# Start of the first feed-forward block: first weight block and first activation tiles loaded and split in halves, with a shorter matmul warm-up

A Trainium2 kernel in raw Bass, reviewed for correctness before it was run.

## The reference

~~~python
import math
import jax, jax.numpy as jnp
from jax import lax
import numpy as np
D_MODEL = 1024
BATCH = 1
SEQ = 512
DEPTH = 1
DEC_BATCH = 1
DEC_SEQ = 64
PAST_LEN = 512
CHUNK = 64
HEAD_DIM = 64
A_HEADS = 8
A_KV_HEADS = 2
A_GROUP = A_HEADS // A_KV_HEADS
WINDOW = 128
WIN_CHUNKS = WINDOW // CHUNK
B_HEADS = 4
D_FF = 2816
ROPE_THETA = 10000.0
RMS_EPS = 1e-6
Q_BLOCK = 128
A_Q_COLS = A_HEADS * HEAD_DIM
A_KV_COLS = A_KV_HEADS * HEAD_DIM
B_QK_COLS = 2 * B_HEADS * HEAD_DIM
B_V_COLS = B_HEADS * 2 * HEAD_DIM
IN_COLS = A_Q_COLS + 2 * A_KV_COLS + 2 * B_QK_COLS + B_V_COLS
MIX_WIDTH = A_Q_COLS + B_V_COLS
SCALE = HEAD_DIM ** -0.5
NEG = -1e30
kernel_name = "hybrid_swa_sink_diff_attn_macaron_step"
def rmsnorm(x, g):
    xf = x.astype(jnp.float32)
    y = xf * lax.rsqrt(jnp.mean(xf * xf, axis=-1, keepdims=True) + RMS_EPS)
    return (y * g.astype(jnp.float32)).astype(x.dtype)
def swiglu(x, wg, wu, wd):
    return (jax.nn.silu(x @ wg) * (x @ wu)) @ wd
def rope(x, pos):
    half = HEAD_DIM // 2
    inv = ROPE_THETA ** (-jnp.arange(half, dtype=jnp.float32) / half)
    ang = pos.astype(jnp.float32)[:, None] * inv[None, :]
    cos, sin = jnp.cos(ang)[:, None, :], jnp.sin(ang)[:, None, :]
    xf = x.astype(jnp.float32)
    x1, x2 = xf[..., :half], xf[..., half:]
    return jnp.concatenate([x1 * cos - x2 * sin, x2 * cos + x1 * sin], axis=-1).astype(x.dtype)
def sink_softmax(s, sink):
    m = jnp.maximum(jnp.max(s, axis=-1, keepdims=True), sink)
    p = jnp.exp(s - m)
    return p / (jnp.sum(p, axis=-1, keepdims=True) + jnp.exp(sink - m))
def swa_prompt(q, k, v, sinks):
    b, s = q.shape[:2]
    nc = s // CHUNK
    qc = q.reshape(b, nc, CHUNK, A_KV_HEADS, A_GROUP, HEAD_DIM)
    def band(t):
        tc = t.reshape(b, nc, CHUNK, A_KV_HEADS, HEAD_DIM)
        tp = jnp.pad(tc, ((0, 0), (WIN_CHUNKS, 0), (0, 0), (0, 0), (0, 0)))
        return jnp.concatenate([tp[:, j:j + nc] for j in range(WIN_CHUNKS + 1)], axis=2)
    kb, vb = band(k), band(v)
    key_chunk = jnp.arange(nc)[:, None] - WIN_CHUNKS + jnp.arange(WIN_CHUNKS + 1)[None, :]
    valid = jnp.repeat(key_chunk >= 0, CHUNK, axis=1)
    sc = jnp.einsum('bcqkgd,bcskd->bckgqs', qc, kb, preferred_element_type=jnp.float32) * SCALE
    sc = jnp.where(valid[None, :, None, None, None, :], sc, NEG)
    p = sink_softmax(sc, sinks.astype(jnp.float32).reshape(1, 1, A_KV_HEADS, A_GROUP, 1, 1))
    o = jnp.einsum('bckgqs,bcskd->bcqkgd', p.astype(v.dtype), vb)
    return o.reshape(b, s, A_Q_COLS)
def swa_sample(q, k_all, v_all, sinks):
    b, t = q.shape[:2]
    sc = jnp.einsum('btkgd,bskd->bkgts', q, k_all, preferred_element_type=jnp.float32) * SCALE
    p = sink_softmax(sc, sinks.astype(jnp.float32).reshape(1, A_KV_HEADS, A_GROUP, 1, 1))
    o = jnp.einsum('bkgts,bskd->btkgd', p.astype(v_all.dtype), v_all)
    return o.reshape(b, t, A_Q_COLS)
def diff_weights(sc, lam):
    p = jax.nn.softmax(sc, axis=-1)
    p = p.reshape(p.shape[0], B_HEADS, 2, p.shape[2], p.shape[3])
    return p[:, :, 0] - lam * p[:, :, 1]
def diff_prompt(q, k, v, lam):
    b, s = q.shape[:2]
    nq = s // Q_BLOCK
    qb = q.reshape(b, nq, Q_BLOCK, 2 * B_HEADS, HEAD_DIM).transpose(1, 0, 2, 3, 4)
    key_chunk = jnp.arange(s) // CHUNK
    def one_block(args):
        qblk, i = args
        q_chunk = (i * Q_BLOCK + jnp.arange(Q_BLOCK)) // CHUNK
        sc = jnp.einsum('bqnd,bsnd->bnqs', qblk, k, preferred_element_type=jnp.float32) * SCALE
        sc = jnp.where(key_chunk[None, :] <= q_chunk[:, None], sc, NEG)
        a = diff_weights(sc, lam)
        return jnp.einsum('bhqs,bshe->bqhe', a.astype(v.dtype), v)
    o = lax.map(one_block, (qb, jnp.arange(nq)))
    return o.transpose(1, 0, 2, 3, 4).reshape(b, s, B_HEADS, 2 * HEAD_DIM)
def diff_sample(q, k_all, v_all, lam):
    sc = jnp.einsum('btnd,bsnd->bnts', q, k_all, preferred_element_type=jnp.float32) * SCALE
    a = diff_weights(sc, lam)
    return jnp.einsum('bhts,bshe->bthe', a.astype(v_all.dtype), v_all)
def layer(x, pos, cache, lp, lam_init):
    (g_ffn1, w1g, w1u, w1d, g_mix, w_in, sinks, lq1, lk1, lq2, lk2,
     g_subln, w_out, g_ffn2, w2g, w2u, w2d) = lp
    b, s = x.shape[:2]
    h = x + 0.5 * swiglu(rmsnorm(x, g_ffn1), w1g, w1u, w1d)
    u = rmsnorm(h, g_mix)
    proj = u @ w_in
    cuts = [int(c) for c in np.cumsum([A_Q_COLS, A_KV_COLS, A_KV_COLS, B_QK_COLS, B_QK_COLS])]
    qa, ka, va, qb, kb, vb = jnp.split(proj, cuts, axis=-1)
    qa = rope(qa.reshape(b, s, A_HEADS, HEAD_DIM), pos).reshape(b, s, A_KV_HEADS, A_GROUP, HEAD_DIM)
    ka = rope(ka.reshape(b, s, A_KV_HEADS, HEAD_DIM), pos)
    va = va.reshape(b, s, A_KV_HEADS, HEAD_DIM)
    qb = rope(qb.reshape(b, s, 2 * B_HEADS, HEAD_DIM), pos)
    kb = rope(kb.reshape(b, s, 2 * B_HEADS, HEAD_DIM), pos)
    vb = vb.reshape(b, s, B_HEADS, 2 * HEAD_DIM)
    lq1f, lk1f = lq1.astype(jnp.float32), lk1.astype(jnp.float32)
    lq2f, lk2f = lq2.astype(jnp.float32), lk2.astype(jnp.float32)
    lam = jnp.exp(jnp.sum(lq1f * lk1f)) - jnp.exp(jnp.sum(lq2f * lk2f)) + lam_init
    if cache is None:
        oa = swa_prompt(qa, ka, va, sinks)
        ob = diff_prompt(qb, kb, vb, lam)
        keep = min(WINDOW, s)
        new = (ka[:, s - keep:], va[:, s - keep:], kb, vb)
    else:
        ca_k, ca_v, cb_k, cb_v = cache
        keep = ca_k.shape[1]
        ka_all = jnp.concatenate([ca_k, ka], axis=1)
        va_all = jnp.concatenate([ca_v, va], axis=1)
        oa = swa_sample(qa, ka_all, va_all, sinks)
        ob = diff_sample(qb, jnp.concatenate([cb_k, kb], axis=1), jnp.concatenate([cb_v, vb], axis=1), lam)
        new = (ka_all[:, -keep:], va_all[:, -keep:], kb, vb)
    ob = (rmsnorm(ob, g_subln) * (1.0 - lam_init)).reshape(b, s, B_V_COLS)
    h = h + jnp.concatenate([oa, ob], axis=-1) @ w_out
    h = h + 0.5 * swiglu(rmsnorm(h, g_ffn2), w2g, w2u, w2d)
    return h, new
def setup_inputs(seed: int = 0) -> dict:
    key = jax.random.key(seed)
    ks = jax.random.split(key, 24)
    nrm = jax.random.normal
    a_cache = min(WINDOW, PAST_LEN)
    return {
        "x_prompt": nrm(ks[0], (BATCH, SEQ, D_MODEL), jnp.float32),
        "x_sample": nrm(ks[1], (DEC_BATCH, DEC_SEQ, D_MODEL), jnp.float32),
        "cache_a_k": nrm(ks[2], (DEPTH, DEC_BATCH, a_cache, A_KV_HEADS, HEAD_DIM), jnp.float32),
        "cache_a_v": nrm(ks[3], (DEPTH, DEC_BATCH, a_cache, A_KV_HEADS, HEAD_DIM), jnp.float32),
        "cache_b_k": nrm(ks[4], (DEPTH, DEC_BATCH, PAST_LEN, 2 * B_HEADS, HEAD_DIM), jnp.float32),
        "cache_b_v": nrm(ks[5], (DEPTH, DEC_BATCH, PAST_LEN, B_HEADS, 2 * HEAD_DIM), jnp.float32),
        "ffn1_norm": 1.0 + 0.02 * nrm(ks[6], (DEPTH, D_MODEL), jnp.float32),
        "ffn1_w_gate": nrm(ks[7], (DEPTH, D_MODEL, D_FF), jnp.float32) * D_MODEL ** -0.5,
        "ffn1_w_up": nrm(ks[8], (DEPTH, D_MODEL, D_FF), jnp.float32) * D_MODEL ** -0.5,
        "ffn1_w_down": nrm(ks[9], (DEPTH, D_FF, D_MODEL), jnp.float32) * D_FF ** -0.5,
        "mix_norm": 1.0 + 0.02 * nrm(ks[10], (DEPTH, D_MODEL), jnp.float32),
        "w_in": nrm(ks[11], (DEPTH, D_MODEL, IN_COLS), jnp.float32) * D_MODEL ** -0.5,
        "attn_sinks": 0.5 * nrm(ks[12], (DEPTH, A_HEADS), jnp.float32),
        "lambda_q1": 0.1 * nrm(ks[13], (DEPTH, HEAD_DIM), jnp.float32),
        "lambda_k1": 0.1 * nrm(ks[14], (DEPTH, HEAD_DIM), jnp.float32),
        "lambda_q2": 0.1 * nrm(ks[15], (DEPTH, HEAD_DIM), jnp.float32),
        "lambda_k2": 0.1 * nrm(ks[16], (DEPTH, HEAD_DIM), jnp.float32),
        "subln_norm": 1.0 + 0.02 * nrm(ks[17], (DEPTH, 2 * HEAD_DIM), jnp.float32),
        "w_out": nrm(ks[18], (DEPTH, MIX_WIDTH, D_MODEL), jnp.float32) * MIX_WIDTH ** -0.5,
        "ffn2_norm": 1.0 + 0.02 * nrm(ks[19], (DEPTH, D_MODEL), jnp.float32),
        "ffn2_w_gate": nrm(ks[20], (DEPTH, D_MODEL, D_FF), jnp.float32) * D_MODEL ** -0.5,
        "ffn2_w_up": nrm(ks[21], (DEPTH, D_MODEL, D_FF), jnp.float32) * D_MODEL ** -0.5,
        "ffn2_w_down": nrm(ks[22], (DEPTH, D_FF, D_MODEL), jnp.float32) * D_FF ** -0.5,
        "final_norm": 1.0 + 0.02 * nrm(ks[23], (D_MODEL,), jnp.float32),
    }
def reference(x_prompt, x_sample, cache_a_k, cache_a_v, cache_b_k, cache_b_v,
              ffn1_norm, ffn1_w_gate, ffn1_w_up, ffn1_w_down, mix_norm, w_in, attn_sinks,
              lambda_q1, lambda_k1, lambda_q2, lambda_k2, subln_norm, w_out,
              ffn2_norm, ffn2_w_gate, ffn2_w_up, ffn2_w_down, final_norm):
    past = cache_b_k.shape[2]
    pos_p = jnp.arange(x_prompt.shape[1])
    pos_s = past + jnp.arange(x_sample.shape[1])
    hp, hs = x_prompt, x_sample
    new_p, new_s = [], []
    for l in range(DEPTH):
        lp = (ffn1_norm[l], ffn1_w_gate[l], ffn1_w_up[l], ffn1_w_down[l], mix_norm[l], w_in[l],
              attn_sinks[l], lambda_q1[l], lambda_k1[l], lambda_q2[l], lambda_k2[l], subln_norm[l],
              w_out[l], ffn2_norm[l], ffn2_w_gate[l], ffn2_w_up[l], ffn2_w_down[l])
        lam_init = 0.8 - 0.6 * math.exp(-0.3 * l)
        hp, sp = layer(hp, pos_p, None, lp, lam_init)
        hs, ss = layer(hs, pos_s, (cache_a_k[l], cache_a_v[l], cache_b_k[l], cache_b_v[l]), lp, lam_init)
        new_p.append(sp)
        new_s.append(ss)
    y_prompt = rmsnorm(hp, final_norm)
    y_sample = rmsnorm(hs, final_norm)
    new_a_k_prompt = jnp.stack([t[0] for t in new_p])
    new_a_v_prompt = jnp.stack([t[1] for t in new_p])
    new_b_k_prompt = jnp.stack([t[2] for t in new_p])
    new_b_v_prompt = jnp.stack([t[3] for t in new_p])
    new_a_k_sample = jnp.stack([t[0] for t in new_s])
    new_a_v_sample = jnp.stack([t[1] for t in new_s])
    new_b_k_sample = jnp.stack([t[2] for t in new_s])
    new_b_v_sample = jnp.stack([t[3] for t in new_s])
    return (y_prompt, y_sample, new_a_k_prompt, new_a_v_prompt, new_b_k_prompt, new_b_v_prompt,
            new_a_k_sample, new_a_v_sample, new_b_k_sample, new_b_v_sample)
_drawn_inputs = setup_inputs
def setup_inputs(seed=0):
    import zlib
    import numpy as np
    out = dict(_drawn_inputs(seed))
    spreads = {}
    factors = {'ffn1_norm': 5.35,
     'mix_norm': 2.901,
     'attn_sinks': 64.0,
     'lambda_k1': 3.125,
     'lambda_k2': 2.813,
     'subln_norm': 40.203,
     'ffn2_norm': 23.699,
     'final_norm': 24.406,
     'cache_b_k': 8.0,
     'cache_b_v': 8.0}
    for name, (base, spread) in spreads.items():
        noise = np.random.default_rng([zlib.crc32(name.encode()), seed]).standard_normal(out[name].shape)
        drawn = base * np.exp(spread * noise) if base else spread * noise
        out[name] = __import__('jax').numpy.asarray(drawn.astype(out[name].dtype))
    for name, factor in factors.items():
        out[name] = (out[name] * factor).astype(out[name].dtype)
    return out
~~~

## The kernel before

This version passed the check below.

Parts that the change does not touch are left out, as marked.

~~~python
import concourse.bass as bass
import numpy as np
from concourse import mybir
from contextlib import ExitStack
FP32 = mybir.dt.float32
FP32R = mybir.dt.float32r
ALU = mybir.AluOpType
ACT = mybir.ActivationFunctionType
AX = mybir.AxisListType
P = 128
D_MODEL, D_FF = 1024, 2816
SEQ, DEC = 512, 64
TOK = SEQ + DEC
HALF = TOK // 2
HALF_TILES = -(-HALF // 128)
CHUNK, HEAD = 64, 64
PAST, A_PAST = 512, 128
KD = D_MODEL // P
KF = D_FF // P
PLAIN = 5
PAIRED = 8
TAIL_FROM = 2 * PAIRED
TAIL = KF - TAIL_FROM
KH = KD // 2
PAIRS = 4
B_HEADS = 4
SEQ_TILES = SEQ // P
TOK_TILES = SEQ_TILES + 1
V_COLS = 640
V_HALF = V_COLS // 2
V_K = KD // 2
RAW_SLOTS, BIG_SLOTS = 3, 2
RAW_SMALL, RAW_BIG = 1280, 1536
RAW_WIDTH = 4608
PART = KH * P
PARTS = 7
H_TILES = PAIRED // 2 * PARTS // 2
X_AT = H_TILES - KD
EPS = 1e-6
NEG = -1e30
SCALE = HEAD ** -0.5
LAM_INIT = 0.2
BANK = 512
TILES = ["ka", "qa0", "qa1", "qa2", "qa3"] + [f"{n}b{h}" for h in range(B_HEADS) for n in "kq"]
LEAD = 2
FILL_START = (0, 6)
FILL = ((3, 0), (0, 0), (2, 0), (3, 0), (1, 4), (1, 0), (1, 0), (1, 0), (3, 0), (0, 3), (1, 0), (0, 0), (1, 0), (0, 3), (3, 0), (1, 1), (0, 3), (2, 1), (2, 0), (3, 3), (0, 2), (0, 2), (4, 2), (0, 5), (3, 0), (1, 2), (3, 2), (4, 2), (2, 0), (3, 1), (0, 0), (2, 2), (3, 0), (0, 1), (3, 0), (1, 1), (2, 1), (1, 3), (4, 0), (3, 9))
ACT_SPLITS = (5, 0, 4, 0, 0, 0, 2, 1, 3, 0, 3, 0, 7, 2, 0, 7)
DVE_SPLITS = (8, 17, 8, 6, 8, 0, 4, 2, 4, 10, 8, 0, 9, 9, 9, 21)
ACT_ROOTS = (1, 0, 0, 0)
DVE_ROOTS = (1, 1, 1, 0)
ROOT_ROUNDS = (1, 1, 1, 6)
HEAD_ROUNDS = (2, 4, 3, 7)
EARLY_FIRST = 2
SCORES_FIRST = (2, 5, 8, 12, 15, 16, 17, 18, 19, 21, 24, 29, 31)
V_BLOCKS = 4
ACT_LATE = (2, 5, 6, 11, 14, 16, 18, 26, 29, 32, 33)
PERIODS = [("st", f) for f in range(PLAIN, PAIRED + 1)] + [("sd", 0, e) for e in range(KH)]
PERIODS += [("st", f) for f in range(PAIRED + 1, TAIL_FROM + 1)] + [("sd", 1, e) for e in range(KH)]
PERIODS += [("st", f) for f in range(TAIL_FROM + 1, KF)] + [("sd", 2, e) for e in range(KH - 1)]
N_PERIODS = len(PERIODS)
PERIOD_AT = {k: p for p, k in enumerate(PERIODS)}
BRIDGE = PERIOD_AT[("sd", 2, 0)]
SDS = sum(k[0] == "sd" for k in PERIODS)
ORDER = [KD - 2] + list(range(KD - 2)) + [KD - 1]
FINISHED = {BRIDGE: (0,), BRIDGE + 1: (1, 2), BRIDGE + 2: (3, 4)}
DOWN_SPLIT = 4
LATE = 2048
def k_tiles(p):
    return TAIL // 2 if p >= BRIDGE else KH
def period_key(ffn, p):
    return (PERIODS[p][0], ffn, *PERIODS[p][1:])
FIRST_TILES = 2
FIRST_BLOCKS = [("qk", b) for b in range(FIRST_TILES)] + [("v", c) for c in range(V_BLOCKS)]
def make_counts():
    loads, groups, units, split_after, landing, room = {}, {}, {}, [], {}, {}
    at = [0, 0, 0]
    run, landed = [None, 0, []], [0] * (RAW_SLOTS + BIG_SLOTS)
    def place(key, n_groups, n_units):
        kind = {"st": "big", "sd": "big", "dn": "dn"}.get(key[0], "small")
        if kind == "dn":
            room[key] = split_after[loads[("dn", key[1], KD - 2) if key[2] == KD - 1 else ("st", key[1], PLAIN)]]
        else:
            if run[0] != kind:
                run[:] = [kind, at[0] - 1, []]
            n_slots = BIG_SLOTS if kind == "big" else RAW_SLOTS
            slot = len(run[2]) % n_slots + (RAW_SLOTS if kind == "big" else 0)
            former = run[2][-n_slots] if len(run[2]) >= n_slots else run[1]
            landed[slot] += 16
            landing[key] = slot, landed[slot]
            if key == ("qk", 0):
                former = loads[("sd", 0, 2, KH - 3)]
            room[key] = split_after[former] if former >= 0 else 0
            run[2].append(at[0])
        loads[key], groups[key], units[key] = at
        at[0] += 1
        at[1] += n_groups
        at[2] += n_units
        split_after.append(at[1])
    for ffn in range(2):
        for f in range(PLAIN):
            place(("gu", ffn, f, 0), 1, 1)
            place(("gu", ffn, f, 1), 1, 1)
        for p in range(N_PERIODS):
            if p == BRIDGE:
                place(("dn", ffn, KD - 2), 2, 1)
            elif p == BRIDGE + 1:
                place(("dn", ffn, KD - 1), 2, 0)
            place(period_key(ffn, p), 4, PARTS)
        units[("dn", ffn, KD - 1)] = at[2]
        at[2] += 1
        if ffn == 0:
            for key in FIRST_BLOCKS:
                place(key, 1, 1)
            for b in range(FIRST_TILES, len(TILES)):
                place(("qk", b), 1, 1)
            for half in ("oa", "ob"):
                for p in range(KH):
                    place((half, p), 1, 1)
    return loads, groups, units, landing, room
LOAD, GROUP, UNIT, LANDING, ROOM = make_counts()
FFN1_UNITS = UNIT[("qk", 0)]
def raw_at(key):
    slot = LANDING[key][0]
    return RAW_SMALL * slot if slot < RAW_SLOTS else RAW_BIG * (slot - RAW_SLOTS)
H_EVENTS = [("B", 1), ("A", 1), ("A", 3), ("B", 3)]
H_EVENTS += [(e, f) for f in range(PLAIN, KF - 1, 2) for e in "BA"]
# ... lines 128 to 130 left out
B11, B21, B22, Q5, Q7, Q6, Q4 = 4, 5, 6, 0, 1, 2, 3
def pair_slot(f, slot):
    if f < TAIL_FROM:
        return PARTS * (f % PAIRED // 2) + slot
    return (PARTS + 1) * ((f - TAIL_FROM) // 2) + slot + (slot >= B21)
SPLIT_X, SPLIT_Y, SPLIT_Z = 0, 2176, 1024
SPLIT_LAST = 2560
GENERIC = FIRST_BLOCKS + [("qk", b) for b in range(FIRST_TILES, len(TILES))]
GENERIC += [(half, p) for half in ("oa", "ob") for p in range(KH)] + [("gu", 1, 0, 0), ("gu", 1, 0, 1), ("gu", 1, 1, 0)]
THREE_FROM = len(FIRST_BLOCKS)
def split_base(key):
    kind = key[0]
    if kind == "gu":
        return (SPLIT_LAST, SPLIT_Z, SPLIT_X)[(2 * key[2] + key[3]) % 3]
    if kind in ("oa", "ob") or kind == "qk" and key[1] >= FIRST_TILES:
        return (SPLIT_X, SPLIT_Y, SPLIT_Z)[(GENERIC.index(key) - THREE_FROM) % 3]
    return (SPLIT_X, SPLIT_Y)[key[-1] % 2]
def split_free(key):
    kind = key[0]
    if kind == "gu":
        _, ffn, f, part = key
        n = 2 * f + part
        if n >= 3:
            return UNIT[("gu", ffn, (n - 3) // 2, (n - 3) % 2)] + 1
        if not ffn:
            return 0
    if kind == "v":
        return UNIT[("v" if key[1] >= 2 else "qk", key[1] % 2 if key[1] < 4 else 0)] + 1
    if kind == "qk" and key[1] < FIRST_TILES:
        return UNIT[("sd", 0, 2, KH - 2)] + (2, PARTS)[key[1]]
    n = GENERIC.index(key) - THREE_FROM
    return UNIT[GENERIC[THREE_FROM + n - 3] if n >= 3 else ("v", (2, 3, 2)[n])] + 1
def two_on(key):
    return GENERIC[GENERIC.index(key) + 2]
FILLERS = [(b, k) for b in range(len(TILES) + KH) for k in range(KD)]
LAST_FILLER = len(TILES) + KH
OA_FROM, OB_FROM = len(TILES) * KD, len(FILLERS)
FILLERS += [(LAST_FILLER, k) for k in range(KH)]
def block_width(key):
    if key[0] == "v":
        return V_K * V_HALF
    return KD * P
WARM_UP = 30
SPREAD_AT = 2
Y_GP = 2
def make_schedule():
    units, rounds = [], []
    for t in range(PAIRS):
        units += [("A", t, 0), ("A", t, 1), ("As", t, 0)]
    for h in range(B_HEADS):
        units += [("Bs", h, 0)] + [("B", h, i) for i in range(SEQ_TILES)] + [("L", h, 0)]
    events, done = [], [0]
    def step():
        heads = sum(e[0] == "L" for e in events)
        pairs = sum(e[0] == "O" and rounds[e[1]] in ends_a for e in events)
        if done[0] >= min(len(FILLERS) - 1, OB_FROM + heads):
            return False
        if done[0] >= OA_FROM and pairs < 2 * PAIRS:
# ... lines 189 to 201 left out
    scored = [n for n, u in enumerate(units) if u[0] != "L"]
    ends_a = [(n, 1 if i == 1 else 0) for n, (kind, _, i) in enumerate(units) if (kind, i) == ("A", 1) or kind == "As"]
    score(0)
    fill(FILL_START[0])
# ... lines 206 to 238 left out
UNITS, ROUNDS, EVENTS = make_schedule()
# ... lines 240 to 279 left out
ACT_EVENTS = with_late_scores(with_roots(with_splits(ACT_SPLITS), ACT_ROOTS), ACT_LATE)
DVE_EVENTS = with_roots(with_splits(DVE_SPLITS), DVE_ROOTS)
# ... lines 282 to 284 left out
def hybrid_step(nc, a, o):
    stack = ExitStack()
    with stack:
        def sb(name, shape, dt=FP32, where=stack):
            return where.enter_context(nc.sbuf_tensor(name, shape, dt))
        def sem(name):
            return stack.enter_context(nc.semaphore(name))
# ... lines 292 to 343 left out
            small = am("small", [P, 16 + 4 + 1 + 4 * HEAD])
            ident2 = am("ident2", [P, DEC])
            diag = am("diag", [P, DEC])
            st = am("st", [P, 2, 8, 4])
            ss_o = am("ss_o", [P, 7, 2, 8])
            inv_sum = am("inv_sum", [P, 2, TOK_TILES, 2])
            lam = am("lam", [P, 27])
            mix_lo = am("mix_lo", [P, KD, TOK], FP32R)
        turned, rope_x = ssq, sq
        sink_p = small[:, 0:16].rearrange("p (t n) -> p t n", t=PAIRS)
        sink_s = small[:, 16:20]
        gsub = small[:, 20:21]
        lvec = small[:, 21:21 + 4 * HEAD].rearrange("p (n d) -> p n d", n=4)
        acc = stack.enter_context(nc.psum_tensor("acc", [P, 8, BANK], FP32))
        NORM_BANK, FINAL_BANK, SPREAD_BANK, COPY_BANK = 6, 0, 2, 4
        x_in = [sem(f"x_in{i}") for i in range(KD // 2)]
        gains_in = sem("gains_in")
        consts_in = sem("consts_in")
        ident_in = sem("ident_in")
        col_done = sem("col_done")
        diag_ready = sem("diag_ready")
        spread = sem("spread")
        cache_in = sem("cache_in")
        raw_in = [sem(f"raw_in{s}") for s in range(RAW_SLOTS + BIG_SLOTS)]
        down_in = sem("down_in")
        parts_in = [sem(f"parts_in{s}") for s in range(BIG_SLOTS)]
        raw_sum = [sem(f"raw_sum{s}") for s in range(BIG_SLOTS)]
        hi_ready = sem("hi_ready")
        split_ready = sem("split_ready")
        block_used = sem("block_used")
        sum_ready = sem("sum_ready")
# ... lines 375 to 444 left out
        T_BANK, O_BANK = 6, 7
        OUT_BANK = (2, 0, 4, 6, 0, 2, 4, 6)
        V_BANK = [2, 3, 0, 4, 5]
        V_SUM_BANK, TOK_SUM_BANK = 4, 2
        A_BANK, B_BANK, C_BANK = (0, 4), (1, 5), (2, 6)
        PRODUCTS = ((A_BANK, 0, B11), (C_BANK, 3, Q5), (A_BANK, 4, Q6), (B_BANK, 1, B21), (A_BANK, 5, Q7),
# ... lines 451 to 488 left out
        DOWN_BANK = (3, 7)
# ... lines 490 to 533 left out
        def _(sp):
            def load_block(key, src, width):
                if ROOM[key]:
                    sp.wait_ge(split_ready, ROOM[key])
                sp.dma_start(raw[:, raw_at(key):raw_at(key) + width], src).then_inc(raw_in[LANDING[key][0]], 16)
            def load_gate_up(ffn, f, part):
                load_block(("gu", ffn, f, part), a[("w1gu", "w2gu")[ffn]][f, :, part, :], KD * P)
            def load_parts(ffn, p):
                slot = LANDING[period_key(ffn, p)][0] - RAW_SLOTS
                n = width(p)
                sp.dma_start(loaded_sums[slot][:, 0:2 * n], period_weights(ffn, p)[:, 3 * n:5 * n]).then_inc(parts_in[slot], 16)
            def load_down(ffn, d):
                sp.wait_ge(split_ready, ROOM[("dn", ffn, d)])
                src = a[("w1d", "w2d")[ffn]][d - (KD - 2)]
                sp.dma_start(down_raw[0], src[:, 0:DOWN_SPLIT * P]).then_inc(down_in, 16)
                sp.dma_start(down_raw[1], src[:, DOWN_SPLIT * P:TAIL * P]).then_inc(down_in, 16)
            def load_ffn(ffn):
                for f in range(PLAIN):
                    if ffn or f >= 2:
                        load_gate_up(ffn, f, 0)
                        load_gate_up(ffn, f, 1)
                    elif f == 1:
                        load_gate_up(ffn, f, 1)
                    if f == 2:
                        load_parts(ffn, 0)
                for p in range(N_PERIODS):
                    if p == BRIDGE - 2:
                        load_down(ffn, KD - 2)
                    elif p == BRIDGE + 2:
                        load_down(ffn, KD - 1)
                    load_block(period_key(ffn, p), period_weights(ffn, p)[:, 0:3 * width(p)], 3 * width(p))
                    if p == 1:
                        sp.wait_ge(c_ready, KH * (ffn + 1))
                    if p:
                        load_parts(ffn, p)
            sp.dma_start(gains[:], a["gains"]).then_inc(gains_in, 16)
            for i in range(KD // 2):
                sp.dma_start(res[:, 2 * i:2 * i + 2, :], a["x"][:, 2 * i:2 * i + 2, :]).then_inc(x_in[i], 16)
                if i == 0:
                    load_gate_up(0, 0, 0)
            load_gate_up(0, 0, 1)
            load_gate_up(0, 1, 0)
            sp.dma_start(ident[:], a["ident"]).then_inc(ident_in, 16)
            load_ffn(0)
            def load_first(key):
                if key[0] == "v":
                    load_block(key, a["w_v"][key[1]], V_K * V_HALF)
                else:
                    load_block(key, a["w_qk"][key[1]], KD * P)
            for key in FIRST_BLOCKS[0:3]:
                load_first(key)
            sp.wait_ge(block_used, FFN1_UNITS)
            sp.dma_start(trig[:], a["trig"]).then_inc(consts_in, 16)
            sp.dma_start(small[:], a["small"]).then_inc(consts_in, 16)
            for key in FIRST_BLOCKS[3:]:
# ... lines 589 to 621 left out
            for t in range(2):
                tok = slice(t * HALF, (t + 1) * HALF)
                for d in range(Y_GP, KD, 2):
                    sp.wait_ge(y_ready, (KD - Y_GP) * t + d - Y_GP + 2)
                    sp.dma_start(o["y"][:, d:d + 2, tok], res[:, d:d + 2, tok]).then_inc(y_stored, 16)
                    if d == KD - 4:
                        sp.wait_ge(y_gp, Y_GP * (t + 1))
                        sp.dma_start(o["y"][:, 0:Y_GP, tok], res[:, 0:Y_GP, tok]).then_inc(y_stored, 16)
            sp.wait_ge(y_stored, 16 * 2 * (1 + (KD - Y_GP) // 2))
            sp.wait_ge(kv_stored, KV_STORES)
# ... lines 632 to 635 left out
        def _(pe):
            def block_ready(key):
                pe.wait_ge(split_ready, GROUP[key] + 1)
            def feature_products(bank, base, k_in_block, hi, lo, k, first, last, token_halves=(0, 1)):
                col = base + k_in_block * P
                for n, (w_part, x_part) in enumerate(((w_hi, hi), (w_hi, lo), (w_lo, hi))):
# ... lines 642 to 659 left out
            def gate_up_block(ffn, f, part, steps=range(KD)):
                key = ("gu", ffn, f, part)
                bank = 4 * (f % 2) + 2 * part
                if steps[0] == 0:
                    block_ready(key)
                    if f >= 2:
                        pe.wait_ge((g_out, u_out)[part], KF * ffn + f - 1)
                    elif ffn and f == 0:
                        pe.wait_ge(res_ready, DOWNS + KD - 3 + part)
                    elif f == 1 and part == 1:
                        pe.wait_ge(r_ready, NORMS_BEFORE[ffn] + 1)
                for k in steps:
                    if f == 0 and part == 0:
                        pe.wait_ge(u_ready, norms_u(2 * ffn) + k + 1)
                    if f == 0 and (part, k) == (1, KD - 2 + (ffn == 0)):
                        token_sums(2 * ffn, NORM_BANK)
                    if f == 1 and part == 0 and k == SPREAD_AT:
                        spread_roots(2 * ffn, NORM_BANK)
                    m = feature_products(bank, split_base(key), k, h_hi, h_lo, X_AT + k, k == 0, k == KD - 1)
                    if f == PLAIN - 1 and part == 1 and k == 0:
                        m.then_inc(x0_free, 1)
                if steps[-1] == KD - 1:
                    m.then_inc(block_used, 1)
            def wait_period_banks(ffn, p, n):
                if n not in (P1, P5, P2):
                    return
                if p < 2:
                    pe.wait_ge(u_out, KF * ffn + PLAIN + p - 1)
                    return
                former = PERIODS[p - 2]
                if former[0] == "st":
                    if n == P1:
                        pe.wait_ge(c21_out, st_count(ffn, former[1]) + 1)
                    else:
# ... lines 694 to 696 left out
            def period_products(ffn, p):
                key = period_key(ffn, p)
                group, snaps = GROUP[key], 4 * (N_PERIODS * ffn + p)
                for n, (banks, c, slot) in enumerate(PRODUCTS):
                    pe.wait_ge(split_ready, group + {P1: 1, P5: 2, P6: 3, P2: 1, P7: 2, P3: 3, P4: 4}[n])
                    wait_period_banks(ffn, p, n)
                    if n in (P6, P7, P3, P4):
# ... lines 704 to 735 left out
            def wait_down(ffn, d, k):
                key = ("dn", ffn, d)
                if k in (0, DOWN_SPLIT):
                    pe.wait_ge(split_ready, GROUP[key] + 1 + (k > 0))
                if d == KD - 2:
                    pe.wait_ge(h_ready, h_count(ffn, *(("A", KF - 5), ("A", KF - 5), ("A", KF - 3), ("A", KF - 3),
# ... lines 742 to 1009 left out
        def _(act):
            def hi_cols(cols, src, key, n_used):
                act.wait_ge(raw_in[LANDING[key][0]], LANDING[key][1])
                if n_used:
                    act.wait_ge(block_used, n_used)
                nc.scalar.activation(cols, src, ACT.Copy).then_inc(hi_ready, 1)
            def hi_block(key):
                base, width = split_base(key), block_width(key)
                hi_cols(w_hi[:, base:base + width], raw[:, raw_at(key):raw_at(key) + width], key, split_free(key))
# ... lines 1019 to 1022 left out
            def hi_loaded_sums(ffn, p):
                slot, count = LANDING[period_key(ffn, p)]
                act.wait_ge(raw_sum[slot - RAW_SLOTS], count)
                act.wait_ge(block_used, former_used(ffn, p, P7))
                nc.scalar.activation(parts_of(w_hi, P5, P7 - P5, p), loaded_of(ffn, p), ACT.Copy).then_inc(hi_ready, 1)
            def hi_sums(ffn, p):
                act.wait_ge(sum_ready, 2 * (N_PERIODS * ffn + p) + 2)
                act.wait_ge(block_used, former_used(ffn, p, P3))
                nc.scalar.activation(parts_of(w_hi, P6, P3 - P6, p), w_sum[:, :, 0:width(p)], ACT.Copy).then_inc(hi_ready, 1)
            def hi_a1(ffn, p):
                hi_cols(parts_of(w_hi, P1, P2 - P1, p), raw_of(ffn, p)[:, 1:3, :], period_key(ffn, p),
                        former_used(ffn, p, P2))
            def hi_a22(ffn, p):
                hi_cols(slots_of(w_hi)[:, P4, 0:width(p)], raw_of(ffn, p)[:, 0, :], period_key(ffn, p),
                        former_used(ffn, p, P4))
            def hi_down(ffn, d, part):
                act.wait_ge(down_in, 32 * (2 * ffn + d - (KD - 2) + 1))
                act.wait_ge(block_used, UNIT[("st", ffn, KF - 1)] + ((DOWN_SPLIT, TAIL)[part] if d == KD - 2 else PARTS))
                nc.scalar.activation(down_cols(down_halves(d)[0], d, part), down_src(part), ACT.Copy).then_inc(hi_ready, 1)
            def square(d):
                if d >= 2:
                    act.wait_ge(ssq_added, d - 1)
                nc.scalar.activation((sq, up)[d % 2][:], res[:, d, :], ACT.Square).then_inc(sq_ready, 1)
            def rms(norm, bank):
                act.wait_ge(sum_done, norm + 1)
                nc.scalar.activation(r_col[:, 0, 0:SEQ_TILES], acc[:, bank, 0:SEQ_TILES], ACT.Sqrt,
                                     scale=1.0 / D_MODEL, bias=eps[:, 0:1])
                nc.scalar.activation(r_col[0:DEC, 0, SEQ_TILES:TOK_TILES], acc[0:DEC, bank, SEQ_TILES:TOK_TILES],
                                     ACT.Sqrt, scale=1.0 / D_MODEL, bias=eps[0:DEC, 0:1]).then_inc(rms_done, 1)
            def row_of_roots(norm, bank):
                act.wait_ge(spread, norm + 1)
                nc.scalar.activation(rrow[:, :].rearrange("p (t n) -> p t n", t=2), acc[:, bank:bank + 2, 0:HALF],
                                     ACT.Copy).then_inc(r_ready, 1)
            def u_hi_part(norm, d):
                nc.scalar.activation((u_hi[:, d, :] if norm == 1 else h_hi[:, X_AT + d, :]), res[:, d, :], ACT.Copy,
                                     scale=gains[:, norm, d:d + 1]).then_inc(uhi_ready, 1)
            act.wait_ge(gains_in, 16)
            act.wait_ge(set_up, 3)
            nc.scalar.activation(rrow[:, 0:1], eps[:], ACT.Copy)
            for d in range(KD):
                act.wait_ge(x_in[d // 2], 16)
                u_hi_part(0, d)
                if d == 0 or d == KD - 1:
                    hi_block(("gu", 0, 0, min(d, 1)))
                if d % 2 and d > 1:
                    square(d // 2 - 1)
            for d in range(3, KD):
                square(d)
            def silu(ffn_no, f):
                act.wait_ge(g_out, KF * ffn_no + f + 1)
                nc.scalar.activation(gate[:], gate[:], ACT.Silu).then_inc(silu_done, 1)
            def pair_hi_b(ffn_no, f):
                act.wait_ge(h_full, KF * ffn_no + f + 1)
                if f == 3:
                    act.wait_ge(x0_free, ffn_no + 1)
                elif f in (PAIRED + 1, 2 * PAIRED + 1):
                    act.wait_ge(block_used, UNIT[("sd", ffn_no, f // PAIRED - 1, KH - 1)] + PARTS)
                at = pair_slot(f, B21)
                nc.scalar.activation(pair_hi[:, at:at + 2, :], side[:, 6:8, :], ACT.Copy).then_inc(hhi_ready, 1)
            def pair_hi_a(ffn_no, f):
                act.wait_ge(q_ready, KF // 2 * ffn_no + f // 2 + 1)
                at, n = pair_slot(f, Q5), a_parts(f)
                nc.scalar.activation(pair_hi[:, at:at + n, :], side[:, 0:n, :], ACT.Copy).then_inc(hhi_ready, 1)
            def pair_hi_e(ffn_no, f):
                act.wait_ge(h_full, KF * ffn_no + f + 1)
                at = pair_slot(f, B11)
                nc.scalar.activation(pair_hi[:, at:at + 2, :], side[:, 4:6, :], ACT.Copy).then_inc(hhi_ready, 1)
            def comb_hi(ffn_no, j):
                act.wait_ge(comb_ready, KH * ffn_no + j + 1)
                b = comb[:, j % 2]
                nc.scalar.activation(c_hi[:, j, 0, :], b[:, 0, :], ACT.Copy)
                nc.scalar.activation(c_hi[:, j, 1:PARTS, :], b[:, 2:PARTS + 1, :], ACT.Copy).then_inc(chi_ready, 1)
            def plain_gate_up(ffn_no, f):
                if f == 0:
                    hi_block(("gu", ffn_no, 1, 0))
                    rms(2 * ffn_no, NORM_BANK)
                if f + 1 < PLAIN:
                    if f == 0:
                        hi_block(("gu", ffn_no, 1, 1))
                        hi_block(("gu", ffn_no, 2, 0))
                        row_of_roots(2 * ffn_no, NORM_BANK)
                        silu(ffn_no, f)
# ... lines 1105 to 1186 left out
            def late_period(ffn_no, p):
# ... lines 1188 to 1208 left out
                if not last:
                    hi_loaded_sums(ffn_no, p + 1)
                    hi_sums(ffn_no, p + 1)
            def residual_next(norm, d, count):
                act.wait_ge(res_ready, count + d + 1)
                act.wait_ge(ssq_added, KD * norm + d)
                u_hi_part(norm, d)
                nc.scalar.activation(sq[:], res[:, d, :], ACT.Square).then_inc(sq_ready, 1)
            def wait_finished(ffn_no, i):
                d = ORDER[i]
# ... lines 1219 to 1230 left out
            def next_square(ffn_no, i):
# ... lines 1232 to 1235 left out
                else:
                    act.wait_ge(ssq_added, KD * norm + i - 1)
                nc.scalar.activation((sq, h_even)[i % 2], res[:, ORDER[i], :], ACT.Square).then_inc(sq_ready, 1)
            def ffn(ffn_no):
                for f in range(PLAIN):
# ... lines 1241 to 1326 left out
            def outputs(r):
# ... lines 1328 to 1331 left out
                if kind[0] == "B":
                    act.wait_ge(o_done, r + 1)
                    if kind == "Bs":
                        if t >= 2:
                            act.wait_ge(ob_turned, t - 1)
                        nc.scalar.activation(o_b[0:DEC, t % 2, SEQ_TILES, :], acc[0:DEC, O_BANK, 0:P],
                                             ACT.Copy).then_inc(o_copied, 1)
                    else:
                        nc.scalar.activation(o_b[:, t % 2, 0:SEQ_TILES, :],
                                             acc[:, O_BANK, :].rearrange("p (t n) -> p t n", t=SEQ_TILES),
                                             ACT.Copy).then_inc(o_copied, 1)
                    act.wait_ge(o_copied, copy_count[n])
                    if t:
# ... lines 1345 to 1387 left out
            for t in range(2):
                tok = slice(t * HALF, (t + 1) * HALF)
                act.wait_ge(res_ready, DOWNS_BEFORE[1] + DOWNS + t)
                if t == 0:
                    act.wait_ge(ssq_added, 4 * KD - 1)
                nc.scalar.activation(sq[:, tok], res[:, KD - 1, tok], ACT.Square).then_inc(last_sq, 1)
                act.wait_ge(sum_done, SUMS_BEFORE[3] + 1 + t)
                full = HALF_TILES - 1
# ... lines 1396 to 1400 left out
                act.wait_ge(spread, 4 + 2 * t)
                nc.scalar.activation(rrow[:, tok], acc[:, COPY_BANK + t, 0:HALF], ACT.Copy).then_inc(final_r, 1)
        @block.vector
        def _(dve):
            chain = [0]
            def then(ins):
                chain[0] += 1
                ins.then_inc(dv, 1)
                dve.wait_ge(dv, chain[0])
            def lo_cols(cols, src, hi, group):
                dve.wait_ge(hi_ready, group + 1)
                return nc.vector.tensor_tensor(cols, src, hi.bitcast(FP32), ALU.subtract).then_inc(split_ready, 1)
            def lo_block(key):
                base, width = split_base(key), block_width(key)
                lo_cols(w_lo[:, base:base + width], raw[:, raw_at(key):raw_at(key) + width],
# ... lines 1416 to 1419 left out
            def lo_loaded_sums(ffn, p):
                lo_cols(parts_of(w_lo, P5, P7 - P5, p), loaded_of(ffn, p), parts_of(w_hi, P5, P7 - P5, p),
                        GROUP[period_key(ffn, p)] + 1)
            def lo_sums(ffn, p):
                lo_cols(parts_of(w_lo, P6, P3 - P6, p), w_sum[:, :, 0:width(p)], parts_of(w_hi, P6, P3 - P6, p),
                        GROUP[period_key(ffn, p)] + 2)
            def lo_a22(ffn, p):
                cols = slots_of(w_lo)[:, P4, 0:width(p)]
                lo_cols(cols, raw_of(ffn, p)[:, 0, :], slots_of(w_hi)[:, P4, 0:width(p)], GROUP[period_key(ffn, p)] + 3)
            def lo_down(ffn, d, part):
                hi, lo = down_halves(d)
                lo_cols(down_cols(lo, d, part), down_src(part), down_cols(hi, d, part), GROUP[("dn", ffn, d)] + part)
            def weight_sums(ffn, p):
                key = period_key(ffn, p)
                made = 2 * (N_PERIODS * ffn + p)
                slot, count = LANDING[key]
                dve.wait_ge(raw_sum[slot - RAW_SLOTS], count)
                dve.wait_ge(raw_in[slot], count)
                if p == 0:
                    dve.wait_ge(c_ready, KH * (ffn + 1))
                else:
                    dve.wait_ge(split_ready, GROUP[period_key(ffn, p - 1)] + 3)
                blocks, loaded, n = raw_of(ffn, p), loaded_of(ffn, p), width(p)
                nc.vector.tensor_tensor(w_sum[:, 0, 0:n], loaded[:, 0, :], blocks[:, 1, :], ALU.add).then_inc(sum_ready, 1)
                dve.wait_ge(sum_ready, made + 1)
                nc.vector.tensor_tensor(w_sum[:, 1, 0:n], w_sum[:, 0, 0:n], blocks[:, 2, :], ALU.add).then_inc(sum_ready, 1)
            def u_lo_part(norm, d):
                hi, lo = (u_hi[:, d, :], u_lo[:, d, :]) if norm == 1 else (h_hi[:, X_AT + d, :], h_lo[:, X_AT + d, :])
                nc.vector.scalar_tensor_tensor(out=lo, in0=res[:, d, :], scalar=gains[:, norm, d:d + 1],
                                               in1=hi.bitcast(FP32), op0=ALU.mult,
                                               op1=ALU.subtract).then_inc(u_ready, 1)
            nc.vector.memset(ones[:], 1.0).then_inc(set_up, 1)
            nc.vector.memset(eps[:], EPS).then_inc(set_up, 1)
            nc.vector.memset(r_col[:], 1.0).then_inc(set_up, 1)
            dve.wait_ge(gains_in, 16)
            for d in range(KD):
                dve.wait_ge(uhi_ready, d + 1)
                u_lo_part(0, d)
                if d == 0 or d == KD - 1:
                    lo_block(("gu", 0, 0, min(d, 1)))
            dve.wait_ge(sq_ready, 2)
            nc.vector.tensor_tensor(ssq[:], sq[:], up[:], ALU.add).then_inc(ssq_added, 2)
            for d in range(2, KD):
                dve.wait_ge(sq_ready, d + 1)
                dve.wait_ge(ssq_added, d)
                nc.vector.tensor_tensor(ssq[:], ssq[:], (sq, up)[d % 2][:], ALU.add).then_inc(ssq_added, 1)
            def halves(t):
                return t.rearrange("p (t n) -> p t n", t=2)
            def gate_out(ffn_no, f):
                dve.wait_ge(block_used, UNIT[("gu", ffn_no, f, 0)] + 1)
                if f:
                    dve.wait_ge(h_full, KF * ffn_no + f)
                bank = 4 * (f % 2)
                nc.vector.tensor_tensor(halves(gate[:, :]), acc[:, bank:bank + 2, 0:HALF], halves(rrow[:, :]),
                                        ALU.mult).then_inc(g_out, 1)
            def up_out(ffn_no, f):
                dve.wait_ge(block_used, UNIT[("gu", ffn_no, f, 1)] + 1)
                if f:
                    wait_up_free(dve, ffn_no, f - 1)
# ... lines 1479 to 1861 left out
            def heads_back(n):
# ... lines 1863 to 1868 left out
                nc.vector.scalar_tensor_tensor(out=mix_lo[:, PAIRS + h, SEQ:TOK], in0=acc[:, bank + 1, 0:DEC],
                                               scalar=lam[:, 6:7], in1=mix_hi[:, PAIRS + h, SEQ:TOK].bitcast(FP32),
                                               op0=ALU.mult, op1=ALU.subtract).then_inc(mix_ready, 1)
            def half_output(p, half):
                if half:
                    dve.wait_ge(block_used, UNIT[("oa", p)] + 1)
# ... lines 1875 to 1913 left out
            def last_output(t):
                tok = slice(t * HALF, (t + 1) * HALF)
                dve.wait_ge(last_half, t + 1)
                nc.vector.scalar_tensor_tensor(out=res[:, KD - 1, tok], in0=acc[:, DOWN_BANK[t], 0:HALF], scalar=0.5,
                                               in1=res[:, KD - 1, tok], op0=ALU.mult, op1=ALU.add).then_inc(res_ready, 1)
            def last_roots(t):
                full = HALF_TILES - 1
# ... lines 1921 to 1949 left out
        def _(gp):
# ... lines 1951 to 1973 left out
            def add_weights(ffn):
                for p in range(N_PERIODS):
                    key = period_key(ffn, p)
                    slot, count = LANDING[key]
                    gp.wait_ge(parts_in[slot - RAW_SLOTS], count)
                    n = 2 * width(p)
                    nc.gpsimd.dma_start(loaded_sums[slot - RAW_SLOTS][:, 0:n], period_weights(ffn, p)[:, 0:n],
                                        accum_op=ALU.add).then_inc(raw_sum[slot - RAW_SLOTS], 16)
            add_weights(0)
            sums(1)
# ... lines 1984 to 2041 left out
KV_STORES = 16 * 7
ONE_LATER = tuple(f for f in range(PLAIN, KF - 1, 2) if f not in (PAIRED - 1, TAIL_FROM - 1))
def a_parts(f):
    return 4 if f == KF - 1 else 6 if f > TAIL_FROM else 5
NORMS_BEFORE = (0, 2)
SUMS_BEFORE = (0, 1, 2, 3)
DOWNS = 2
DOWNS_BEFORE = (0, DOWNS + KD)
last_round = {u: r for r, (u, _) in enumerate(ROUNDS)}
units_bs = [n for n, u in enumerate(UNITS) if u[0] == "Bs"]
HEAD_ORDER = np.concatenate([np.arange(0, 16), np.arange(32, 48), np.arange(16, 32), np.arange(48, 64)])
def kernel(**inputs):
# ... lines 2054 to 2100 left out
    dims = np.tile(HEAD_ORDER, 2)
# ... lines 2102 to 2105 left out
    sink_s = np.concatenate([np.tile(sinks[0:4], (HEAD, 1)), np.tile(sinks[4:8], (HEAD, 1))], axis=0)
    lam = np.concatenate([x[n][0] for n in ("lambda_q1", "lambda_k1", "lambda_q2", "lambda_k2")])[None]
    small = np.concatenate([np.tile(sink_p, (P, 1)), sink_s, x["subln_norm"][0][:, None], np.tile(lam, (P, 1))], axis=1)
# ... lines 2109 to 2129 left out
    a = {k: nc.dram_tensor(f"in_{k}", v.shape, mybir.dt.from_np(v.dtype), kind="ExternalInput").ap()
         for k, v in arrays.items()}
    o = {k: nc.dram_tensor(f"out_{k}", s, FP32, kind="ExternalOutput").ap() for k, s in outs.items()}
# ... lines 2133 to 2148 left out
~~~

## The change

The change shortens the time before the first real matmul. The first gate weight block is loaded as two 512-column DMAs, interleaved with single-column loads of `res` 0 and 1. ScalarE and VectorE can then split the first half into high and low parts while the second half is still arriving. The block now counts as two split groups, TensorE waits for the second group only at `k == KH`, and the warm-up falls from 30 to 16 because the real work starts sooner.

~~~diff
--- before.py
+++ after.py
@@ -65,8 +65,9 @@
 ORDER = [KD - 2] + list(range(KD - 2)) + [KD - 1]
 FINISHED = {BRIDGE: (0,), BRIDGE + 1: (1, 2), BRIDGE + 2: (3, 4)}
 DOWN_SPLIT = 4
 LATE = 2048
+FIRST_BLOCK = ("gu", 0, 0, 0)
 def k_tiles(p):
     return TAIL // 2 if p >= BRIDGE else KH
 def period_key(ffn, p):
     return (PERIODS[p][0], ffn, *PERIODS[p][1:])
@@ -85,9 +86,9 @@
                 run[:] = [kind, at[0] - 1, []]
             n_slots = BIG_SLOTS if kind == "big" else RAW_SLOTS
             slot = len(run[2]) % n_slots + (RAW_SLOTS if kind == "big" else 0)
             former = run[2][-n_slots] if len(run[2]) >= n_slots else run[1]
-            landed[slot] += 16
+            landed[slot] += 32 if key == FIRST_BLOCK else 16
             landing[key] = slot, landed[slot]
             if key == ("qk", 0):
                 former = loads[("sd", 0, 2, KH - 3)]
             room[key] = split_after[former] if former >= 0 else 0
@@ -98,9 +99,9 @@
         at[2] += n_units
         split_after.append(at[1])
     for ffn in range(2):
         for f in range(PLAIN):
-            place(("gu", ffn, f, 0), 1, 1)
+            place(("gu", ffn, f, 0), 2 if ("gu", ffn, f, 0) == FIRST_BLOCK else 1, 1)
             place(("gu", ffn, f, 1), 1, 1)
         for p in range(N_PERIODS):
             if p == BRIDGE:
                 place(("dn", ffn, KD - 2), 2, 1)
@@ -169,9 +170,9 @@
 def block_width(key):
     if key[0] == "v":
         return V_K * V_HALF
     return KD * P
-WARM_UP = 30
+WARM_UP = 16
 SPREAD_AT = 2
 Y_GP = 2
 def make_schedule():
     units, rounds = [], []
@@ -355,9 +356,9 @@
         gsub = small[:, 20:21]
         lvec = small[:, 21:21 + 4 * HEAD].rearrange("p (n d) -> p n d", n=4)
         acc = stack.enter_context(nc.psum_tensor("acc", [P, 8, BANK], FP32))
         NORM_BANK, FINAL_BANK, SPREAD_BANK, COPY_BANK = 6, 0, 2, 4
-        x_in = [sem(f"x_in{i}") for i in range(KD // 2)]
+        x_in = [sem(f"x_in{i}") for i in range(KD // 2 + 1)]
         gains_in = sem("gains_in")
         consts_in = sem("consts_in")
         ident_in = sem("ident_in")
         col_done = sem("col_done")
@@ -566,12 +567,15 @@
                         sp.wait_ge(c_ready, KH * (ffn + 1))
                     if p:
                         load_parts(ffn, p)
             sp.dma_start(gains[:], a["gains"]).then_inc(gains_in, 16)
-            for i in range(KD // 2):
-                sp.dma_start(res[:, 2 * i:2 * i + 2, :], a["x"][:, 2 * i:2 * i + 2, :]).then_inc(x_in[i], 16)
-                if i == 0:
-                    load_gate_up(0, 0, 0)
+            for i in range(2):
+                sp.dma_start(res[:, i, :], a["x"][:, i, :]).then_inc(x_in[i], 16)
+                at = raw_at(FIRST_BLOCK) + i * PART
+                sp.dma_start(raw[:, at:at + PART], a["w1gu"][0, :, 0, i * PART:(i + 1) * PART]).then_inc(
+                    raw_in[LANDING[FIRST_BLOCK][0]], 16)
+            for i in range(1, KD // 2):
+                sp.dma_start(res[:, 2 * i:2 * i + 2, :], a["x"][:, 2 * i:2 * i + 2, :]).then_inc(x_in[i + 1], 16)
             load_gate_up(0, 0, 1)
             load_gate_up(0, 1, 0)
             sp.dma_start(ident[:], a["ident"]).then_inc(ident_in, 16)
             load_ffn(0)
@@ -674,8 +678,10 @@
                     if f == 0 and (part, k) == (1, KD - 2 + (ffn == 0)):
                         token_sums(2 * ffn, NORM_BANK)
                     if f == 1 and part == 0 and k == SPREAD_AT:
                         spread_roots(2 * ffn, NORM_BANK)
+                    if key == FIRST_BLOCK and k == KH:
+                        pe.wait_ge(split_ready, GROUP[key] + 2)
                     m = feature_products(bank, split_base(key), k, h_hi, h_lo, X_AT + k, k == 0, k == KD - 1)
                     if f == PLAIN - 1 and part == 1 and k == 0:
                         m.then_inc(x0_free, 1)
                 if steps[-1] == KD - 1:
@@ -1058,13 +1064,20 @@
                                      scale=gains[:, norm, d:d + 1]).then_inc(uhi_ready, 1)
             act.wait_ge(gains_in, 16)
             act.wait_ge(set_up, 3)
             nc.scalar.activation(rrow[:, 0:1], eps[:], ACT.Copy)
+            def hi_first(half):
+                slot, count = LANDING[FIRST_BLOCK]
+                act.wait_ge(raw_in[slot], count - 16 + 16 * half)
+                base, at = split_base(FIRST_BLOCK) + half * PART, raw_at(FIRST_BLOCK) + half * PART
+                nc.scalar.activation(w_hi[:, base:base + PART], raw[:, at:at + PART], ACT.Copy).then_inc(hi_ready, 1)
             for d in range(KD):
-                act.wait_ge(x_in[d // 2], 16)
+                act.wait_ge(x_in[d if d < 2 else d // 2 + 1], 16)
                 u_hi_part(0, d)
-                if d == 0 or d == KD - 1:
-                    hi_block(("gu", 0, 0, min(d, 1)))
+                if d < 2:
+                    hi_first(d)
+                if d == KD - 1:
+                    hi_block(("gu", 0, 0, 1))
                 if d % 2 and d > 1:
                     square(d // 2 - 1)
             for d in range(3, KD):
                 square(d)
@@ -1454,10 +1467,14 @@
             dve.wait_ge(gains_in, 16)
             for d in range(KD):
                 dve.wait_ge(uhi_ready, d + 1)
                 u_lo_part(0, d)
-                if d == 0 or d == KD - 1:
-                    lo_block(("gu", 0, 0, min(d, 1)))
+                if d < 2:
+                    base, at = split_base(FIRST_BLOCK) + d * PART, raw_at(FIRST_BLOCK) + d * PART
+                    lo_cols(w_lo[:, base:base + PART], raw[:, at:at + PART], w_hi[:, base:base + PART],
+                            GROUP[FIRST_BLOCK] + d)
+                if d == KD - 1:
+                    lo_block(("gu", 0, 0, 1))
             dve.wait_ge(sq_ready, 2)
             nc.vector.tensor_tensor(ssq[:], sq[:], up[:], ALU.add).then_inc(ssq_added, 2)
             for d in range(2, KD):
                 dve.wait_ge(sq_ready, d + 1)
~~~

## The check

The check is the build for the chip, then a run in the instruction-level simulator with its race detector on. The run must end, and the outputs must be finite and agree with the reference within bounds. The ways it can end:

A. it passes
B. a data race: two accesses to the same memory (SBUF, PSUM or DRAM) that nothing orders, a PSUM bank conflict among them
C. a semaphore race: a wait that different increments can meet, or an increment or clear that is not ordered with a wait and can change what the wait sees
D. deadlock or hang: instructions wait on each other for ever, whether the build finds the cycle, the simulator stops, or the run times out
E. NaN or inf turns up in an output or on the way
F. wrong values: finite, but they differ from the reference by more than the check allows
G. a read of memory that was never written or still holds another tile's data, or an access out of bounds
H. the build refuses the kernel: no space, an operand or instruction that the hardware rules do not allow, or a check of the builder such as low-precision accumulation
I. the chip stops the program with an error

## The review, before the run

**Group and landing counts.** `place` gives `FIRST_BLOCK` two groups, so `GROUP[("gu",0,0,0)] = 0` and the next block has group 2. ScalarE increments `hi_ready` in the order first half, second half, `("gu",0,0,1)`, giving 1, 2, 3. VectorE's `lo_cols` waits for 1 and 2, and `lo_block` of `("gu",0,0,1)` waits for 3. TensorE's `block_ready` waits for `split_ready` 1, and the added wait at `k == KH` asks for 2. These agree. Later `ROOM` and `GROUP` values come from the same counters and shift by one together. The load that reuses slot 0, `("gu",0,1,1)`, gets `ROOM = split_after[0] = 2`, so it waits for both halves to be consumed.

**Addresses.** `PART = 512` and the block is `KD * P = 1024` wide. The halves cover raw columns 0..511 and 512..1023 of a 1280-column slot. In `w_hi` and `w_lo` they start at 2560 and 3072. The DRAM slice matches, and `k < KH` touches only the first half. Safe.

**`x_in`.** There are five semaphores with one DMA each. Columns 0 and 1 use indices 0 and 1. Columns 2/3, 4/5 and 6/7 use 2, 3 and 4, and SP signals `x_in[i + 1]` for `i` = 1..3. The ScalarE index `d if d < 2 else d // 2 + 1` matches. VectorE reads `res` behind `uhi_ready`, and the early squares read columns already waited for.

**Deadlock.** ScalarE waits only for DMAs in this stretch. VectorE waits for ScalarE in the same order, and TensorE waits for VectorE. No cycle.

**Warm-up.** Fewer warm-up matmuls should change time only. That code is not shown, but nothing shown depends on the number.

**Numerics.** The same Copy and subtract run on the same elements, in two pieces.

**`raw_in[0]`, the least trusted place.** SP issues, with no wait between them:
- `res[:, 0]`, on `x_in[0]`;
- weight half 0, `then_inc(raw_in[0], 16)`;
- `res[:, 1]`, on `x_in[1]`;
- weight half 1, `then_inc(raw_in[0], 16)`.

Both weight DMAs are therefore in flight on one semaphore. `hi_first(0)` then runs `act.wait_ge(raw_in[slot], count - 16 + 16 * half)`, which is 32 − 16 + 0 = 16. The total of 16 need not come from half 0. The Trainium skill's "DMA: Bandwidth & Descriptors" says each participating SDMA engine adds its own share, that DMAs on one queue do not complete in order, and that two in-flight DMAs sharing a semaphore can satisfy a wait meant for the first. For example, 10 increments of half 0 and 6 of half 1 meet the wait while part of `raw[:, 0:512]` has not landed.

The earlier wait on `x_in[0]` does not help, since it covers a different DMA. The wait for 32 in `hi_first(1)` is sound, because only both full increments reach it.

The previous code never waited on a partial count like this. Each raw slot had one load in flight, held back by `ROOM`. Each `x` load had its own semaphore. The two `load_down` DMAs share `down_in`, but `hi_down` waits for multiples of 32 even for part 0. A race detector should object to the wait for 16, since either unordered DMA can supply it. Ordered in-order completion per queue in the simulator is the main way this could pass. The repair is a separate semaphore for one half, or for each.

Chances: A 15%, B 6%, C 73%, D 2%, E 0.5%, F 1%, G 1.5%, H 0.5%, I 0.5%.

Forecast: C

## The result

The version failed with a semaphore race.

~~~text
SemaphoreRace: Activation (I-8969) waits for semaphore $112 raw_in0 >= 16, which can be met by SP (I-54) (incremented it to 16) and also by SP (I-56) (incremented it to 32): on hardware the wait may pass after either.
~~~

## The repair

A later version passed the same check. Against the failing version:

~~~diff
--- before.py
+++ after.py
@@ -81,19 +81,19 @@
         kind = {"st": "big", "sd": "big", "dn": "dn"}.get(key[0], "small")
         if kind == "dn":
             room[key] = split_after[loads[("dn", key[1], KD - 2) if key[2] == KD - 1 else ("st", key[1], PLAIN)]]
         else:
             if run[0] != kind:
                 run[:] = [kind, at[0] - 1, []]
             n_slots = BIG_SLOTS if kind == "big" else RAW_SLOTS
             slot = len(run[2]) % n_slots + (RAW_SLOTS if kind == "big" else 0)
             former = run[2][-n_slots] if len(run[2]) >= n_slots else run[1]
-            landed[slot] += 32 if key == FIRST_BLOCK else 16
+            landed[slot] += 16
             landing[key] = slot, landed[slot]
             if key == ("qk", 0):
                 former = loads[("sd", 0, 2, KH - 3)]
             room[key] = split_after[former] if former >= 0 else 0
             run[2].append(at[0])
         loads[key], groups[key], units[key] = at
         at[0] += 1
         at[1] += n_groups
         at[2] += n_units
@@ -352,18 +352,19 @@
             mix_lo = am("mix_lo", [P, KD, TOK], FP32R)
         turned, rope_x = ssq, sq
         sink_p = small[:, 0:16].rearrange("p (t n) -> p t n", t=PAIRS)
         sink_s = small[:, 16:20]
         gsub = small[:, 20:21]
         lvec = small[:, 21:21 + 4 * HEAD].rearrange("p (n d) -> p n d", n=4)
         acc = stack.enter_context(nc.psum_tensor("acc", [P, 8, BANK], FP32))
         NORM_BANK, FINAL_BANK, SPREAD_BANK, COPY_BANK = 6, 0, 2, 4
         x_in = [sem(f"x_in{i}") for i in range(KD // 2 + 1)]
+        first_in = sem("first_in")
         gains_in = sem("gains_in")
         consts_in = sem("consts_in")
         ident_in = sem("ident_in")
         col_done = sem("col_done")
         diag_ready = sem("diag_ready")
         spread = sem("spread")
         cache_in = sem("cache_in")
         raw_in = [sem(f"raw_in{s}") for s in range(RAW_SLOTS + BIG_SLOTS)]
         down_in = sem("down_in")
@@ -566,19 +567,19 @@
                     if p == 1:
                         sp.wait_ge(c_ready, KH * (ffn + 1))
                     if p:
                         load_parts(ffn, p)
             sp.dma_start(gains[:], a["gains"]).then_inc(gains_in, 16)
             for i in range(2):
                 sp.dma_start(res[:, i, :], a["x"][:, i, :]).then_inc(x_in[i], 16)
                 at = raw_at(FIRST_BLOCK) + i * PART
                 sp.dma_start(raw[:, at:at + PART], a["w1gu"][0, :, 0, i * PART:(i + 1) * PART]).then_inc(
-                    raw_in[LANDING[FIRST_BLOCK][0]], 16)
+                    raw_in[LANDING[FIRST_BLOCK][0]] if i else first_in, 16)
             for i in range(1, KD // 2):
                 sp.dma_start(res[:, 2 * i:2 * i + 2, :], a["x"][:, 2 * i:2 * i + 2, :]).then_inc(x_in[i + 1], 16)
             load_gate_up(0, 0, 1)
             load_gate_up(0, 1, 0)
             sp.dma_start(ident[:], a["ident"]).then_inc(ident_in, 16)
             load_ffn(0)
             def load_first(key):
                 if key[0] == "v":
                     load_block(key, a["w_v"][key[1]], V_K * V_HALF)
@@ -1060,20 +1061,22 @@
                 nc.scalar.activation(rrow[:, :].rearrange("p (t n) -> p t n", t=2), acc[:, bank:bank + 2, 0:HALF],
                                      ACT.Copy).then_inc(r_ready, 1)
             def u_hi_part(norm, d):
                 nc.scalar.activation((u_hi[:, d, :] if norm == 1 else h_hi[:, X_AT + d, :]), res[:, d, :], ACT.Copy,
                                      scale=gains[:, norm, d:d + 1]).then_inc(uhi_ready, 1)
             act.wait_ge(gains_in, 16)
             act.wait_ge(set_up, 3)
             nc.scalar.activation(rrow[:, 0:1], eps[:], ACT.Copy)
             def hi_first(half):
-                slot, count = LANDING[FIRST_BLOCK]
-                act.wait_ge(raw_in[slot], count - 16 + 16 * half)
+                if half:
+                    act.wait_ge(raw_in[LANDING[FIRST_BLOCK][0]], LANDING[FIRST_BLOCK][1])
+                else:
+                    act.wait_ge(first_in, 16)
                 base, at = split_base(FIRST_BLOCK) + half * PART, raw_at(FIRST_BLOCK) + half * PART
                 nc.scalar.activation(w_hi[:, base:base + PART], raw[:, at:at + PART], ACT.Copy).then_inc(hi_ready, 1)
             for d in range(KD):
                 act.wait_ge(x_in[d if d < 2 else d // 2 + 1], 16)
                 u_hi_part(0, d)
                 if d < 2:
                     hi_first(d)
                 if d == KD - 1:
                     hi_block(("gu", 0, 0, 1))
~~~

## Which parts matter

Each of these was run through the same check:

- only the part of the repair at lines 90 to 90 (from `landed[slot] += 32 if key == FIRST_BLOCK else 16`) of the failing version: failed with a data race ("RaceCondition: Single-core race (core 0) / READ(raw) without proper synchronization with prior op WRITE(raw) that updates raw_in0 to 16, but this READ only waited on raw_in0 >= 0. The prior op is SDMA packets on HWDGE queue of SP (qSPDynamicHW) engines 0,1,2,3,4,5,6,7,8,9,10,11,12,13,14,15 (#2 on engine 0). / Prior Instruction I-54 :  SP DMACopy out=[dt.float32@raw_set:[[4608, 128], [1, 512]]] in=[dt.float32@in_w1gu_set:[[2048, 128], [1, 512]]] queue=qSPDynamicHW mode=Copy oob_is_err=True cce_op=AluOpType.bypass single_packet=False ant_dge_precooked=True")
- only the part of the repair at lines 361 to 361 (from `gains_in = sem("gains_in")`) of the failing version: failed with a semaphore race, as before
- the repair without its part at lines 90 to 90 (from `landed[slot] += 32 if key == FIRST_BLOCK else 16`) of the failing version: deadlocked ("DeadlockException: Deadlock detected! / simulate(): machine quiescent with 49 timeline(s) still parked — deadlock: /   core 0 I-11329: parked on SemWait { wait: SyncWait { sync_type: semaphore, id: 123, ant_name: Some("hi_ready"), wait_mode: sem_ge_imm, wait_value: Some(2), wait_reg: None }, receive_overhead_ns: 7 }")
- the repair without its part at lines 575 to 575 (from `raw_in[LANDING[FIRST_BLOCK][0]], 16)`) of the failing version: deadlocked ("DeadlockException: Deadlock detected! / simulate(): machine quiescent with 27 timeline(s) still parked — deadlock: /   core 0 I-11325: parked on SemWait { wait: SyncWait { sync_type: semaphore, id: 123, ant_name: Some("hi_ready"), wait_mode: sem_ge_imm, wait_value: Some(1), wait_reg: None }, receive_overhead_ns: 7 }")
- the repair without its part at lines 1069 to 1070 (from `slot, count = LANDING[FIRST_BLOCK]`) of the failing version: failed with a data race ("RaceCondition: Single-core race (core 0) / READ(raw) without proper synchronization with prior op WRITE(raw) that updates first_in to 16, but this READ only waited on first_in >= 0. The prior op is SDMA packets on HWDGE queue of SP (qSPDynamicHW) engines 0,1,2,3,4,5,6,7,8,9,10,11,12,13,14,15 (#2 on engine 0). / Prior Instruction I-54 :  SP DMACopy out=[dt.float32@raw_set:[[4608, 128], [1, 512]]] in=[dt.float32@in_w1gu_set:[[2048, 128], [1, 512]]] queue=qSPDynamicHW mode=Copy oob_is_err=True cce_op=AluOpType.bypass single_packet=False ant_dge_precooked=Tr")

## Why

**The lines.** SP issues two loads for the first weight block in `for i in range(2):`. In the failing version both signal the same semaphore, `raw_in[LANDING[FIRST_BLOCK][0]], 16)`, which is `raw_in[0]`. SP waits for nothing between them. ScalarE's `hi_first` waits with `act.wait_ge(raw_in[slot], count - 16 + 16 * half)`.

**The arithmetic.** `landed[slot] += 32 if key == FIRST_BLOCK else 16` makes `count` 32. Half 0 therefore waits for 32 − 16 + 0 = 16, and half 1 for 32. The two loads together add 32, and nothing ties the first 16 to half 0.

The message says this: the wait for `raw_in0 >= 16` "can be met by SP (I-54) (incremented it to 16) and also by SP (I-56) (incremented it to 32)". SP's order is gains, `res[:, 0]`, half 0, `res[:, 1]`, half 1. I-54 and I-56 are two apart, which fits the two halves with the `res[:, 1]` load between them. The only printed wait for 16 on this semaphore is `hi_first(0)`.

**What the repair does.** Four pieces work together:
- `first_in = sem("first_in")` creates the new semaphore.
- `raw_in[LANDING[FIRST_BLOCK][0]] if i else first_in, 16)` sends half 0 there.
- `act.wait_ge(first_in, 16)` makes ScalarE's half 0 wait on it, and half 1 wait for the full landing count.
- `landed[slot] += 16` restores the count, because `raw_in[0]` now gets only half 1's 16.

**The runs of parts** show that the edits depend on each other:
- The declaration alone failed as before.
- Only `landed[slot] += 16` gives `count` = 16, so half 0 waits for 16 − 16 = 0. The tool reported a data race with a READ that "only waited on raw_in0 >= 0".
- The repair without the new wait makes the same wait for 0, while half 0 signals `first_in`. This is again a data race on `raw`.
- The repair without the changed DMA line leaves `first_in` at 0. ScalarE stays in `hi_first(0)`, and the parked wait `hi_ready` ≥ 1 matches VectorE's `lo_cols` for half 0.
- The repair without `landed[slot] += 16` leaves half 1 waiting for 32 while its load brings 16. In code order, SP has already issued half 1 and comes later to `load_gate_up(0, 1, 1)`, the next load of slot 0, whose `ROOM` is `split_after[0]` = 2. SP waits there for VectorE's second split, VectorE waits for `hi_ready` ≥ 2, and ScalarE, at `hi_first(1)`, must raise that. The reported wait value of 2 agrees.

**Cure or silence.** This is a cure. The first 16 on `first_in` and the first 16 on `raw_in[0]` now each come from exactly one DMA. The next DMA on `raw_in[0]` is held until both halves have been split.

**Unrelated.** The repair leaves alone `WARM_UP = 16`, the five `x_in` semaphores, the two groups in `place`, the `split_ready` wait at `k == KH` and VectorE's halves. All of them stand in the passing version.

**Not settled.** The check stopped on the race, so no output of the failing version is shown. Whether its simulated values were right is unknown. A smaller edit, with both halves waiting for `count`, would also remove the partial wait but give up the early start; not run.

## On a chip

A hazard on a chip, when the DMA engines drift far enough apart. The Trainium skill's page "DMA: Bandwidth & Descriptors" reports that two DMAs in flight on one semaphore let a wait pass before the first has fully landed, with stale partitions seen on trn2 in another program. Here ScalarE could then build part of `w_hi` from bytes of `raw` that had not arrived, which can give wrong values without an error; this kernel's failing version was not run on a chip.

## The review in hindsight

The review was right. The deciding step was to ask which DMAs can supply the value 16, not whether the totals add up: "The total of 16 need not come from half 0." It got there by listing SP's four loads in order and seeing that two share `raw_in[0]` with no wait between them. It then worked out 32 − 16 + 0 = 16 from the wait expression.

The comparison with `down_in` also helped. Two DMAs share that semaphore as well, but `hi_down` waits in multiples of 32, so no partial count is trusted. The repair it named, a separate semaphore for one half, is the one that passed.

One supporting line is inexact: "ScalarE waits only for DMAs in this stretch." Inside the `for d in range(KD)` loop, `square(2)` runs at `d` = 7 and waits on `ssq_added`, which VectorE raises. The conclusion of no cycle still holds. ScalarE issues its last `u_hi_part` and `hi_block(("gu", 0, 0, 1))` before that wait, and these are all that VectorE needs from that trip to reach its first `ssq_added` increment.

## What to carry to other kernels

When one DMA is cut into pieces so that a consumer can start early, check each wait on the pieces, those below the total first: list every DMA that can be in flight on that semaphore and ask whether another could supply the count. Give each piece that is waited for separately while another may be in flight its own semaphore, or wait for the full total; in both cases check that no later DMA on that semaphore can supply part of the count. When a piece moves to another semaphore, change the producer, the wait and every table of cumulative counts together; the partial repairs run here ended in data races or deadlocks, apart from the declaration alone, which left the semaphore race as it was.
